# A change to a kernel

A Trainium2 kernel in Tile. Each change is traced through the code before it is run; then its result is given, and at the end why.

## The inputs

From the reference program:

~~~python
D_MODEL = 1024
BATCH = 1
SEQ = 2048
DEPTH = 1
D_MIX = 2 * D_MODEL
D_ATT = D_MIX // 2
ATT_HEAD_DIM = 64
ATT_HEADS = D_ATT // ATT_HEAD_DIM
ATT_STEPS = 128
DILATIONS = (1, 4, 16)
D_SSM = D_MIX - D_ATT
SSM_HEAD_DIM = 64
SSM_HEADS = D_SSM // SSM_HEAD_DIM
SSM_GROUPS = 2
SSM_STATE = 128
CONV_WIDTH = 4
CHUNK = 128
D_CONV = D_SSM + 2 * SSM_GROUPS * SSM_STATE
D_IN_PROJ = 4 * D_ATT + D_SSM + D_CONV + SSM_HEADS
SPLITS = (D_ATT, 2 * D_ATT, 3 * D_ATT, 4 * D_ATT, 4 * D_ATT + D_SSM, 4 * D_ATT + D_SSM + D_CONV)
NORM_EPS = 1e-5
kernel_name = 'hybrid_dilated_attn_ssd_block'
_drawn_inputs = setup_inputs
def setup_inputs(seed: int = 0) -> dict:
    key = jax.random.key(seed)
    ks = jax.random.split(key, 14)
    beta = (8.0 * DEPTH) ** -0.25
    f32 = jnp.float32
    x = jax.random.normal(ks[0], (BATCH, SEQ, D_MODEL), f32)
    col_scale = np.ones((D_IN_PROJ,), np.float32)
    col_scale[2 * D_ATT:3 * D_ATT] = beta
    col_scale[4 * D_ATT + D_SSM:4 * D_ATT + 2 * D_SSM] = beta
    w_in = jax.random.normal(ks[1], (DEPTH, D_MODEL, D_IN_PROJ), f32) * (D_MODEL ** -0.5) * jnp.asarray(col_scale)
    conv_w = jax.random.normal(ks[2], (DEPTH, CONV_WIDTH, D_CONV), f32) * (CONV_WIDTH ** -0.5)
    conv_b = 0.02 * jax.random.normal(ks[3], (DEPTH, D_CONV), f32)
    dt0 = jnp.exp(jax.random.uniform(ks[4], (DEPTH, SSM_HEADS), f32, math.log(1e-3), math.log(1e-1)))
    dt_bias = dt0 + jnp.log(-jnp.expm1(-dt0))
    a_log = jnp.log(jax.random.uniform(ks[5], (DEPTH, SSM_HEADS), f32, 1.0, 16.0))
    d_skip = 1.0 + 0.1 * jax.random.normal(ks[6], (DEPTH, SSM_HEADS), f32)
    att_norm_g = 1.0 + 0.1 * jax.random.normal(ks[7], (DEPTH, D_ATT), f32)
    ssm_norm_g = 1.0 + 0.1 * jax.random.normal(ks[8], (DEPTH, D_SSM), f32)
    w_out = jax.random.normal(ks[9], (DEPTH, D_MIX, D_MODEL), f32) * (D_MIX ** -0.5) * beta
    ln_g = 1.0 + 0.1 * jax.random.normal(ks[10], (DEPTH, D_MODEL), f32)
    ln_b = 0.02 * jax.random.normal(ks[11], (DEPTH, D_MODEL), f32)
    return {'x': x, 'w_in': w_in, 'conv_w': conv_w, 'conv_b': conv_b, 'dt_bias': dt_bias,
            'a_log': a_log, 'd_skip': d_skip, 'att_norm_g': att_norm_g, 'ssm_norm_g': ssm_norm_g,
            'w_out': w_out, 'ln_g': ln_g, 'ln_b': ln_b}
def setup_inputs(seed=0):
    import zlib
    import numpy as np
    out = dict(_drawn_inputs(seed))
    spreads = {}
    factors = {'conv_b': 3.806, 'ln_b': 2.849, 'd_skip': 2.683}
    for name, (base, spread) in spreads.items():
        noise = np.random.default_rng([zlib.crc32(name.encode()), seed]).standard_normal(out[name].shape)
        drawn = base * np.exp(spread * noise) if base else spread * noise
        out[name] = __import__('jax').numpy.asarray(drawn.astype(out[name].dtype))
    for name, factor in factors.items():
        out[name] = (out[name] * factor).astype(out[name].dtype)
    return out
~~~

## The kernel

This version passes the check below. Parts that the changes do not touch are left out, as marked.

~~~python
from contextlib import ExitStack
import numpy as np
import concourse.bass as bass
import concourse.tile as tile
from concourse import mybir
from concourse._compat import with_exitstack
F32 = mybir.dt.float32
F32R = mybir.dt.float32r
AF = mybir.ActivationFunctionType
OP = mybir.AluOpType
PSUM = bass.MemoryType.PSUM
DRAM = bass.MemoryType.DRAM
S = 2048
D = 1024
NR = 16
NJ = 128
# ... lines 17 to 22 left out
def hybrid_layer(ctx, tc, xb, xc, w52, wv, wdt, convw, convb, dtb, alog, dskp, gcol, wout,
                 lng, lnb, tabs, cst, out):
    nc = tc.nc
    def dap(t, off, ap):
        return bass.AP(tensor=t.tensor, offset=t.offset + off, ap=ap)
    ORDER = [*range(8, 16), *range(8)]
    consts = ctx.enter_context(tc.tile_pool(name="consts", bufs=1))
    dram = ctx.enter_context(tc.tile_pool(name="scr", bufs=1, space=DRAM))
    def dtile(name, shape):
        return dram.tile(shape, F32, name=name, tag=name)
# ... lines 33 to 35 left out
    d_v = [dtile(f"d_v{d}", [16, 128, D]) for d in range(2)]
# ... lines 37 to 49 left out
    ident = consts.tile([128, 128], F32, name="ident")
    one = consts.tile([128, 1], F32, name="one")
# ... lines 52 to 56 left out
    with ExitStack() as c1:
        pp = c1.enter_context(tc.tile_pool(name="pp", bufs=5, space=PSUM))
        ss = c1.enter_context(tc.tile_pool(name="ss", bufs=3, space=PSUM))
        tp = c1.enter_context(tc.tile_pool(name="tp", bufs=1, reuse_waits="tile"))
        T = {}
        def home(nm, x, dt=F32R):
            return tp.tile([128, 4, 512], dt, name=f"T{nm}{x}")
        wp = c1.enter_context(tc.tile_pool(name="wp", bufs=1, reuse_waits="tile"))
        ev = c1.enter_context(tc.tile_pool(name="ev", bufs=6, reuse_waits="tile"))
        late = c1.enter_context(tc.tile_pool(name="late", bufs=1))
# ... lines 67 to 74 left out
        class Tokens:
# ... lines 76 to 98 left out
            def at(self, nm, s):
                return self.r["X"][s.start] if nm == "X" else self.r[nm][:, s]
# ... lines 101 to 133 left out
        def column_load(q, ct0, ct1, queue, part=False):
            def load(nm, ct, h):
                q[nm] = wp.tile([128, 4, 128], F32, name="wr", bufs=7)
                queue.dma_start(q[nm], w52[ct][:, 4 * h:4 * h + 4, :])
            def first():
                if not part:
                    q["S1"] = wp.tile([128, 4, 128], F32, name="wr", bufs=7)
                load("A11", ct0, 0)
            steps = [first, lambda: load("A12", ct0, 1), lambda: load("A22", ct1, 1)]
            return steps if part else steps + [lambda: load("A21", ct1, 0)]
        def wide_load(q, s, pool):
            def load(nm, queue, ks=(0, 1, 2, 3)):
                ci, kh = int(nm[1]) - 1, int(nm[2]) - 1
                if ks[0] == 0:
                    q[nm] = pool.tile([128, 4, 256], F32, name=nm) if nm != "A12" else wp.tile([128, 4, 256], F32, name="w4")
# ... lines 149 to 186 left out
        def column_reload(W, u, q):
            def step(i):
# ... lines 189 to 191 left out
                else:
                    nm = {0: "A11", 2: "A12", 5: "A22"}[i]
# ... lines 194 to 204 left out
        def products(W, fin, to=None):
            def mm(ps, i, start=True):
                w, (th, tl) = W[i], T[LEFT[i]]
                for k in range(4):
                    nc.tensor.matmul(ps, w[:, 0, k], th[:, k], start=start and k == 0, stop=False,
                                     skip_group_check=not start)
                    nc.tensor.matmul(ps, w[:, 0, k], tl[:, k], start=False, stop=False,
                                     skip_group_check=not start)
                    nc.tensor.matmul(ps, w[:, 1, k], th[:, k], start=False, stop=(k == 3),
                                     skip_group_check=not start)
# ... lines 215 to 221 left out
            pa, pd, pc, pb = [pp.tile([128, 512], F32, name="pp") for _ in range(4)]
# ... lines 223 to 244 left out
        def wide_products(W, fin, ramp=False, more=lambda nm: None):
            def mm(ps, i, start=True):
                w, (th, tl) = W[i], T[LEFT[i]]
                order = [(r, k) for r in range(4) for k in range(4)]
                if ramp and i < 4:
                    order.sort(key=lambda x: x[1])
                for r, k in order:
                    o, t = ps[r // 2][:, 256 * (r % 2):256 * (r % 2) + 256], slice(r * NJ, r * NJ + NJ)
                    for j in range(3):
                        nc.tensor.matmul(o, (th, tl)[j == 1][:, k, t], w[:, int(j == 2), k],
                                         start=start and r % 2 == k == j == 0, stop=(k == 3 and j == 2),
                                         skip_group_check=True)
                return ps
# ... lines 258 to 263 left out
            pa, pc = t[0::2], t[1::2]
            def first():
                p5.extend(both(mm(pc, 1)))
                more("T1")
                flush()
# ... lines 269 to 299 left out
        def steps_of(p, pool, wd):
# ... lines 301 to 313 left out
            def turn():
# ... lines 315 to 319 left out
                add = lambda o, a, b: nc.vector.tensor_tensor(o, a, b, op=OP.add)
# ... lines 321 to 330 left out
        def wout_load(pool, j):
            e, hf = j // 2, j % 2
# ... lines 333 to 374 left out
        def conv_steps(U, i):
            acc, out = {}, []
            def first(c):
                acc[c] = ss.tile([128, 512], F32, name="ss")
                nc.scalar.activation(acc[c], U[:, 4 * c:4 * c + 4, :].rearrange("p s j -> p (s j)"), AF.Copy,
                                     scale=cw[:, i, 0:1])
# ... lines 381 to 407 left out
        def decays(dp):
# ... lines 409 to 448 left out
            pc = ss.tile([128, 512], F32, name="ss")
# ... lines 450 to 452 left out
            cs = late.tile([128, 16, 16], F32, name="wdr")
# ... lines 454 to 459 left out
            for i in range(2):
                nc.tensor.transpose(pt2[:, i * 128:(i + 1) * 128],
                                    cs.rearrange("p n h -> p (n h)")[:, i * 128:(i + 1) * 128], ident)
            cst2 = dp.tile([128, 2, 128], F32, name="cst2")
            nc.vector.tensor_copy(cst2, pt2[:, 0:256].rearrange("p (i l) -> p i l", l=128))
            nc.sync.dma_start(dap(d_cs, 0, [[128, 128], [128 * 128, 2], [1, 128]]), cst2)
        def copy_v(s, b):
            o = (b % 4 * 512 + b // 4 * 16) * D + 512 * s
            nc.gpsimd.dma_start(dap(d_v[1], b * 128 * D + 512 * s, [[16 * D, 8], [D, 16], [1, 512]]),
                                dap(d_v[0], o, [[64 * D, 8], [D, 16], [1, 512]]))
# ... lines 470 to 479 left out
        def ssd_decay(A):
            n, g = A["n"], A["g"]
            A["csb"] = csb = sd.tile([128, 8, 128], F32, name="csb", bufs=1)
            nc.scalar.dma_start(csb, dap(d_cs, (n * 16 + g * 8) * 128, [[0, 128], [128, 8], [1, 128]]))
        def ssd1(A):
            n, g, xs, bc, csb = [A[k] for k in ("n", "g", "xs", "bc", "csb")]
            px = ss.tile([128, 512], F32, name="ss")
            for c in range(4):
                nc.tensor.transpose(px[:, c * 128:(c + 1) * 128], xs[:, c, :], ident)
# ... lines 489 to 491 left out
            nc.tensor.transpose(pb[:, 0:128], bc[:, 0, :], ident)
            nc.tensor.matmul(pb[:, 128:256], bc[:, 0, :], bc[:, 1, :], start=True, stop=True)
            if n < 15:
                A["bs"] = bs = [sd.tile([128, 128], F32R, name=f"bs{p}", bufs=b) for p, b in (("h", 2), ("l", 1))]
                nc.scalar.copy(bs[0], pb[:, 0:128])
# ... lines 497 to 499 left out
            for h in range(8):
                nc.scalar.activation(mt[:, h, :], csb[:, h, :], AF.Relu, scale=-1.0,
                                     bias=cs[:, n, 8 * g + h:8 * g + h + 1])
        def ssd2(A):
# ... lines 504 to 509 left out
            if n < 15:
                A["xds"] = xds = [sd.tile([128, 512], F32R, name=f"xde{p}") for p in "hl"]
                nc.scalar.copy(xds[0], A["xde"])
# ... lines 513 to 544 left out
        def ssd5(A):
            n, g, xd, zt = [A[k] for k in ("n", "g", "xd", "zt")]
            if n < 15:
                bs, xds = A["bs"], A["xds"]
                pst = ss.tile([128, 512], F32, name="ss")
                for i, (a, b) in enumerate(((0, 0), (0, 1), (1, 0))):
# ... lines 551 to 572 left out
        def ssd_plan():
            nonlocal sd, H
            cps.close()
            sd = c1.enter_context(tc.tile_pool(name="sd", bufs=1, side="right", reuse_waits="tile"))
# ... lines 577 to 579 left out
            for i, at in enumerate(spots):
                n0 = at - count[0]
# ... lines 582 to 592 left out
        def ask(m, n, queue):
# ... lines 594 to 596 left out
            if kind == "v":
                if n == 1 and ph == 1 and i == 1:
                    f = wide_load(Q.setdefault(m + 1, {}), i, vr)
                    for t, nm in ((0, "A11"), (0, "A21"), (1, "A22"), (1, "A12")):
                        after(t, lambda nm=nm: f(nm, queue))
# ... lines 602 to 606 left out
            for t, f in zip(times, column_load(Q.setdefault(m + n, {}), ct, ct + 1, queue, ph == 2)):
# ... lines 608 to 631 left out
        with tc.manual_schedule(engines={E.PE, E.DVE, E.Activation, E.Pool}):
# ... lines 633 to 658 left out
            nc.scalar.copy(wdr[:, :, 0:16], wdraw)
# ... lines 660 to 662 left out
            nc.sync.dma_start(ident, cst[:, 0:128])
# ... lines 664 to 674 left out
            cs = None
            een = late.tile([128, 15, 16], F32, name="een")
            dec = late.tile([128, 15, 16], F32, name="dec")
            first = [("S1", "A21", "A22", OP.add), ("T1r", (0, 1)), (1, "S1"), ("T1r", (2, 3)), ("T1",),
                     ("S1", "S1", "A11"), ("T2r", (0, 1)), (3, "S1"), ("T2r", (2, 3))]
            for t, fs in enumerate((first, [("T2",)], [("B22",), ("A12", "A12", "S1"), ("T3r",), (4, "A12")],
# ... lines 681 to 689 left out
            for m, (ph, (kind, i)) in enumerate(jobs):
                p = ph % 2
                if m + 1 < len(jobs):
                    prepare(m)
                    if jobs[m + 1][0] != ph:
                        tok = Tokens(jobs[m + 1][0] % 2)
                        for t, nm in ((0, "R12"), (1, "R11"), (3, "R22"), (5, "R21")):
                            after(t, lambda nm=nm, k=tok: k.load(nm, nc.gpsimd))
# ... lines 698 to 702 left out
                if kind == "v":
# ... lines 704 to 711 left out
                    more = lambda nm, m=m, dt=dt: [dt[0](n) for n in MORE.get(m, {}).get(nm, ())]
# ... lines 713 to 749 left out
    with ExitStack() as c2:
        qk = [c2.enter_context(tc.tile_pool(name=f"qk{i}", bufs=1, side="right", reuse_waits="tile")) for i in range(2)]
        stp = c2.enter_context(tc.tile_pool(name="stp", bufs=2, side="right", reuse_waits="tile"))
        cm_ = c2.enter_context(tc.tile_pool(name="cm", bufs=1, side="right", reuse_waits="tile"))
        psN = c2.enter_context(tc.tile_pool(name="psN", bufs=1, space=PSUM, reuse_waits="tile"))
        io = c2.enter_context(tc.tile_pool(name="io", bufs=1, reuse_waits="tile"))
        psS = c2.enter_context(tc.tile_pool(name="psS", bufs=4, space=PSUM, reuse_waits="tile"))
        psT = c2.enter_context(tc.tile_pool(name="psT", bufs=2, space=PSUM, reuse_waits="tile"))
# ... lines 758 to 764 stand in the diff
            t = qk[A["pr"] % 2].tile([128, NR, NJ], F32, name=x)
            nc.gpsimd.dma_start(f2(t), (d_q if x == "q" else d_k)[A["pr"]])
            A[x] = {0: t} if x == "q" else t
        def load_tab(A, d, queue=nc.sync):
            pr = A["pr"]
# ... lines 770 to 784 stand in the diff
                c = kh * 16 + blk
            elif d == 1:
                c = 64 + blk // 4 * 16 + kh * 4 + blk % 4
            else:
                c = 128 + kh * 16 + blk
            return A["st"][:, c:c + 1]
        def first(d, qd, b):
            return d == 0 or qd == 0 and (d == 1 or b == 0)
        def permute(A, d):
            src, t = A["q"][0], io.tile([128, 16, 128], F32, name="ex", bufs=3)
            A["q"][d] = t
            for i in range(4):
                if d == 1:
                    for a in range(2):
                        nc.gpsimd.tensor_copy(
                            t.rearrange("p (n b) (a s j) -> p b a n s j", b=4, a=2, s=4)[:, i, a],
                            src.rearrange("p (b s) (n a j) -> p b a n s j", b=4, n=4, a=2)[:, i, a])
                else:
                    nc.gpsimd.tensor_copy(
# ... lines 804 to 833 stand in the diff
                    t = tab[:, h, 0:128] if cs.stop - cs.start == 128 else tab[:, h, 128:320]
                    nc.vector.tensor_tensor_reduce(P[:, h, cs], sp[h][:, cs], t, -0.125, 3.0e38, OP.add, OP.min,
                                                   accum_out=stat(A, 0, d, h, blk))
            return P
        def exponentials(A, d, qd, half, P, h):
            for i in range(2):
                blk, cs = 4 * qd + 2 * i + half, cols(d, qd, half, i)
                p = P[:, h, cs]
                nc.scalar.activation(p, p, AF.Exp, bias=stat(A, 0, d, h, blk), scale=-1.0,
                                     accum_out=stat(A, 1, d, h, blk))
        def warm(A):
            ps = psT.tile([128, 512], F32, name="T")
            x = A["k"]
            for n in range(2):
                nc.tensor.matmul(ps, x[:, 0, :], x[:, 4:8, :].rearrange("p r j -> p (r j)"), start=True, stop=True)
        def transposes(d, qd, half, P):
# ... lines 850 to 867 stand in the diff
            if half == 0:
# ... lines 869 to 898 stand in the diff
                    if d == 0:
# ... lines 900 to 911 stand in the diff
            ps = psT.tile([128, 512], F32, name="T")
            nc.tensor.transpose(ps[0:w, 0:128], st[:, 128 * part:128 * part + w], ident)
            t = cm_.tile([128, 128], F32, name="sT", bufs=1)
            rows, j = ((slice(64, 128), 16), (slice(0, 64), 4))[part]
            if part == 0:
                nc.scalar.copy(t[0:64], ps[0:64, 0:128])
            nc.scalar.copy(t[rows].rearrange("p (r a j) -> p a r j", a=2, j=j),
                           ps[rows, 0:128].rearrange("p (a r j) -> p a r j", a=2, j=j))
            if part == 0:
                nc.sync.dma_start(dap(dst, 0, [[128, 64], [1, 128]]), t[0:64])
                for n in range(4):
                    nc.sync.dma_start(dap(dst, 4 * S + 32 * n, [[512, 16], [128, 4], [1, 32]]),
                                      t[64 + 16 * n:80 + 16 * n].rearrange("b (s j) -> b s j", j=32))
            else:
                for kh in range(4):
                    nc.sync.dma_start(dap(dst, (8 + kh) * S, [[8, 16], [128, 16], [1, 8]]),
                                      t[16 * kh:16 * kh + 16].rearrange("b (r j) -> b r j", j=8))
        def gather(A):
            cm = A["cm"] = cm_.tile([128, 3, 2, 32], F32, name="cm")
            (nc.gpsimd if A["pr"] == 7 else nc.sync).dma_start(cm, dap(d_st[A["pr"]], 0, [[32, 128], [2 * S, 6], [1, 32]]))
        def weights(A, part):
            m_, s_ = A["cm"][:, :, 0], A["cm"][:, :, 1]
            eng = nc.vector if A["pr"] == 7 else nc.gpsimd
            if part == 0:
                mm = A["mm"] = cm_.tile([128, 32], F32, name="mm")
                nc.vector.tensor_tensor(mm, m_[:, 0], m_[:, 1], op=OP.min)
                nc.vector.tensor_tensor(mm, mm, m_[:, 2], op=OP.min)
                eng.tensor_tensor(m_, mm[:, None, :].to_broadcast([128, 3, 32]), m_, op=OP.subtract)
            mm = A["mm"]
            if part == 1:
                nc.scalar.activation(m_, m_, AF.Exp)
                eng.tensor_tensor(s_, s_, m_, op=OP.mult)
                eng.tensor_tensor(mm, s_[:, 0], s_[:, 1], op=OP.add)
                eng.tensor_tensor(mm, mm, s_[:, 2], op=OP.add)
            if part == 2:
                nc.vector.reciprocal(mm, mm)
                eng.tensor_tensor(m_, m_, mm[:, None, :].to_broadcast([128, 3, 32]), op=OP.mult)
                nc.sync.dma_start(dap(d_wd[A["pr"]], 0, [[32, 128], [2 * S, 3], [1, 32]]), m_)
        def broadcast(A, d):
            wb = A["w", d] = cm_.tile([128, NR, NJ], F32, name="wb", bufs=3)
            if d and A["pr"] < 7:
                nc.vector.memset(wb[:, 0, 0:1], 0.0)
            for h in range(2):
                nc.sync.dma_start(f2(wb[64 * h:64 * h + 64]), dap(d_wd[A["pr"]], (d * 2 + h) * S, [[0, 64], [1, S]]))
        def load_z(A):
            A["zt"] = cm_.tile([128, NR, NJ], F32, name="wb", bufs=3)
            nc.sync.dma_start(f2(A["zt"]), d_za[A["pr"]])
        def keep_u(A, queue):
            queue.dma_start(dap(d_ua, A["pr"] * 128, [[7 * 128, 128], [128 * 7 * 128, 16], [1, 128]]),
                            A["u"].rearrange("p (n t) -> p n t", t=128))
        def combine(A, k):
# ... lines 963 to 967 left out
            if k in (0, 1, 3):
# ... lines 969 to 971 left out
                wb = A["wb"] = A.pop(("w", d))
                eng.tensor_tensor(wb, A["num"][d], wb, op=OP.mult)
                if k == 0:
                    A["acc"] = wb
            elif k < 5:
                eng.tensor_tensor(A["wb"], A["wb"], A["acc"], op=OP.add)
                A["acc"] = A["wb"]
            elif last:
                for i in range(4):
                    u7.append(io.tile([128, 2, 2, 128], F32, name="PT", bufs=4).rearrange("p a b t -> p (a b) t"))
                    eng.tensor_tensor(u7[i].rearrange("p n (r j) -> p r n j", j=8), pv(A["acc"])[:, :, 4 * i:4 * i + 4],
                                      pv(zt7)[:, :, 4 * i:4 * i + 4], op=OP.mult)
            else:
                zt = A["zt"]
                u = f2(cm_.tile([128, NR, NJ], F32, name="wb", bufs=3))
                eng.tensor_tensor(pu(u), pv(A["acc"]), pv(zt), op=OP.mult)
                A["u"] = u
        ring = {"ex": (io, 3), "v": (io, 3), "vs": (io, 3), "num": (cm_, 6), "wb": (cm_, 3)}
# ... lines 990 to 994 left out
        def load_w(e, hf, name=None, queue=nc.gpsimd):
            if name:
                W[e] = big(name).rearrange("p (a c) -> p a c", a=2)
            s = slice(0, D) if hf is None else slice(hf * 512, hf * 512 + 512)
            queue.dma_start(W[e][:, :, s], d_wo[e][:, :, s])
        def row():
            return f2(io.tile([128, 2, 512], F32, name="P", bufs=3))
        def part(t, a):
            return t[:, a * D:a * D + D].rearrange("p (c t) -> p c t", t=128)
        def fetch_raw(n, br, u=None):
            u = raw[n, br] = (row() if u is None else u).rearrange("p (c t) -> p c t", t=128)
            queue = nc.gpsimd if (n, br) in ((0, 0), (1, 0)) else nc.sync
            if br:
                for g in range(2):
                    queue.dma_start(u[:, 4 * g:4 * g + 4], d_us[g][n])
            else:
                queue.dma_start(u[:, 0:7], d_ua[n])
        def split(n, br, cs=slice(0, 8), parts=(0, 1)):
# ... lines 1013 to 1015 left out
            if not br and cs.stop == 8:
                nc.vector.tensor_copy(u[:, 7, :], u7[n // 4][:, n % 4])
            if 0 in parts:
                nc.scalar.copy(part(t, 0)[:, cs], u[:, cs])
            if 1 in parts:
                (nc.gpsimd if (n, br) == (0, 1) else nc.vector).tensor_tensor(
                    part(t, 1)[:, cs], u[:, cs], part(t, 0)[:, cs].bitcast(F32), op=OP.subtract)
        def squares(n, br):
# ... lines 1024 to 1026 left out
            sr[n, br] = f2(io.tile([128, 2, 128], F32, name=tbs[0], bufs=1))[:, 0:128]
            nc.vector.tensor_reduce(sr[n, br], u.rearrange("p c t -> p t c"), axis=mybir.AxisListType.X, op=OP.add)
        def residual(n):
            o = O[n] = os_[n // 2][:, n % 2 * D:n % 2 * D + D] if n < 4 else O.pop(n - 4)
# ... lines 1031 to 1034 left out
        banks = [("S", psS), ("S", psS), ("S", psS), ("S", psS), ("T", psT), ("T", psT)]
        pns = ["N0", "N1"]
        def product(n, br, hf):
            t = SP[n, br]
            uh, ul = part(t, 0), part(t, 1)
            s = slice(hf * 512, hf * 512 + 512)
# ... lines 1041 to 1048 left out
            if hf:
# ... lines 1050 to 1055 left out
            nc.scalar.activation(r, pn[:, 0:1], AF.Sqrt, bias=epst, scale=1.0 / D)
            nc.vector.reciprocal(r, r)
            return ps
        def add(n, br, hf, ps):
            r, o = small[:, 8 * n + br:8 * n + br + 1], O[n][:, hf * 512:hf * 512 + 512]
            nc.vector.scalar_tensor_tensor(o, ps, r, o, op0=OP.mult, op1=OP.add)
        def norm(n):
            o = O[n]
            stt = small[:, 128 + 12 * (n % 2):140 + 12 * (n % 2)].rearrange("p (h c) -> p h c", h=2)
            for hf in range(2):
                nc.vector.bn_stats(stt[:, hf], o[:, hf * 512:hf * 512 + 512])
# ... lines 1067 to 1071 left out
            rows = out[n * 128:(n + 1) * 128]
            if n == 15:
                for s in (slice(0, 512), slice(512, D)):
# ... lines 1075 to 1077 left out
                    nc.sync.dma_start(rows[:, s], o[:, s])
                return
            nc.vector.tensor_scalar(o, o, mv[:, 0:1], sd_, op0=OP.subtract, op1=OP.mult)
            nc.gpsimd.tensor_tensor(o, o, lg, op=OP.mult)
            nc.gpsimd.tensor_tensor(o, o, lb, op=OP.add)
            nc.sync.dma_start(rows, o)
        O = {}
# ... lines 1085 to 1094 stand in the diff
        E = mybir.EngineType
        with tc.manual_schedule(engines={E.PE, E.DVE, E.Activation, E.Pool, E.SP}):
            for i in range(len(todo) + TA + 1):
                if i < len(todo):
                    pr, d, qd, half = todo[i]
                    if i == 0:
                        pairs[0] = load_pair(0)
                        load_tab(pairs[0], 0, nc.gpsimd)
                        load_x(pairs[0], "q")
                        load_x(pairs[0], "k")
# ... lines 1105 to 1113 stand in the diff
                    P = pts[i] = scores(pairs[pr], d, qd, half)
                    unit = lambda h, A=pairs[pr], u=(d, qd, half), P=P: exponentials(A, *u, P, h)
                    unit(0)
                    split_ = i > TA and todo[i - TA - 1][1] == 0 and todo[i - TA - 1][3] == 1
                    if not split_:
                        unit(1)
                    if i < 4:
                        warm(pairs[0])
                if 0 <= i - TA < len(todo):
                    pr, d, qd, half = todo[i - TA]
                    pts[i - TA] = transposes(d, qd, half, pts[i - TA])
                if i > TA:
                    pr, d, qd, half = todo[i - TA - 1]
                    values(pairs[pr], d, qd, half, pts.pop(i - TA - 1))
                    if i < len(todo) and split_:
                        unit(1)
                    if (d, qd, half) == (1, 3, 1):
                        statistics(pairs[pr], 0)
                    if (d, qd, half) == (2, 3, 1):
                        if pr < 7:
                            load_tab(pairs[pr + 1], 1)
# ... lines 1135 to 1151 stand in the diff
                    if pr and at in ((0, 3, 0), (1, 0, 1), (1, 2, 0)):
                        broadcast(pairs[pr - 1], d + (at == (1, 2, 0)))
                    if pr < 7 and at == (1, 1, 1):
                        load_tab(pairs[pr + 1], 0)
                    if pr and at == (2, 0, 0):
                        load_z(pairs[pr - 1])
                    if pr == 7 and at in ((2, 0, 1), (2, 1, 0)):
                        split(0, 1, slice(4 * qd, 4 * qd + 4), (0,))
                    if pr == 7 and at == (2, 1, 0):
                        split(0, 1, parts=(1,))
                    if at in STEPS:
                        k, x, nx, *dd = STEPS[at]
                        if pr and k is not None:
# ... lines 1165 to 1179 stand in the diff
                    if at == (1, 2, 0):
                        X = big("ex", F32)
                        for j in range(2):
                            fetch_raw(j, 1, X[:, j * D:j * D + D])
        with tc.manual_schedule(engines={E.PE, E.DVE, E.Activation, E.Pool}):
            A = pairs[7]
            small = stp.tile([128, 192], F32, name="st")
            os_.append(X)
            free.append(big("ex"))
# ... lines 1189 to 1194 left out
            items = [(4 * j + k, hf) for j in range(2) for k, hf in
                     ((0, 0), (1, 0), (2, 0), (0, 1), (1, 1), (2, 1), (3, 0), (3, 1))]
            items += [(k, hf) for k in range(8, 32) for hf in range(2)]
# ... lines 1198 to 1200 left out
            for i, (k, hf) in enumerate(items):
                n, br = ops[k]
                ps = product(n, br, hf)
                adds.append((n, br, hf, ps))
                if i == 2:
# ... lines 1206 to 1211 left out
                    load_w(0, 0, "num")
# ... lines 1213 to 1218 left out
                if br == 0 and hf:
                    norm(n)
                if i in splits:
# ... lines 1222 to 1230 left out
                    if i == 0:
                        keep_u(pairs[6], nc.scalar)
# ... lines 1233 to 1238 left out
                if i == 3:
                    fetch_raw(0, 0)
                    for j in range(2, 4):
                        scaled(j)
                    for j in range(3, 6):
                        combine(A, j)
# ... lines 1245 to 1252 stand in the diff
                        load_w(e, 1)
                    lgb = big("wb", F32)
                    lg, lb = lgb[:, 0:D], lgb[:, D:2 * D]
                    nc.sync.dma_start(lg, dap(lng, 0, [[0, 128], [1, D]]))
                    nc.sync.dma_start(lb, dap(lnb, 0, [[0, 128], [1, D]]))
                    split(0, 0)
# ... lines 1259 to 1262 left out
def _tables():
# ... lines 1264 to 1266 left out
    def fill(lo, qpos, kpos, dil):
        steps = qpos - kpos
        ok = (steps >= 0) & (steps <= 128)
        for h in range(16):
            t[h, :, lo:lo + steps.shape[1]] = np.where(ok, np.float32(-8.0) * slopes[h] * (steps * dil).astype(np.float32),
                                                       np.float32(-8.0 * BIG))
    fill(0, p[:, None], p[None, :], 16)
    c = np.arange(192)
    for lo, dil, within, kw in ((128, 4, 4 * (p % 16) + p % 64 // 16, 16 * (p % 64 // 16) + 4 * (p % 4) + p % 16 // 4),
                                (448, 1, 16 * (p % 4) + np.array(RR)[p % 64 // 4],
# ... lines 1277 to 1283 stand in the diff
    c = np.zeros((128, 256), np.float32)
    p = np.arange(128)
    tl = 16 * (p % 8) + np.array(RR)[p // 8]
    c[:, 0:128] = np.eye(128)
    c[:, 128:256] = tl[:, None] <= tl[None, :]
    return c
def _arrays(x, w_in, conv_w, conv_b, dt_bias, a_log, d_skip, att_norm_g, ssm_norm_g, w_out, ln_g, ln_b):
    A = {}
# ... lines 1292 to 1300 left out
    A["convb"] = conv_b[0].reshape(12, 128).T
    A["dtb"] = np.broadcast_to(dt_bias[0], (128, 16))
    A["alog"] = np.broadcast_to(a_log[0], (128, 16))
    A["dskp"] = np.repeat(d_skip[0].reshape(8, 2).T, 64, axis=0)
    A["gcol"] = np.concatenate([att_norm_g[0], ssm_norm_g[0]]).reshape(16, 128).T
# ... lines 1306 to 1311 left out
def kernel(**inputs):
# ... lines 1313 to 1316 left out
    args = [nc.dram_tensor(n, a.shape, mybir.dt.from_np(a.dtype), kind="ExternalInput").ap()
            for n, a in arrays.items()]
    args.append(nc.dram_tensor("out_0_dram", (S, D), F32, kind="ExternalOutput").ap())
# ... lines 1320 to 1324 left out
~~~

## The check

Each version is built for the chip and then run in the instruction-level simulator with its race detector on. The run must end, and the outputs must be finite and agree with the reference within bounds. A version can fail by a data race, a semaphore race, a deadlock, NaN or inf, wrong values, a read of memory that it has not written, or a refusal by the build. The simulator fills memory that was never written with NaN and refuses most reads of bytes that still belong to an earlier tile. Tile gives a tile its slot at its first write; tiles of one tag take their slots in the order in which the code first writes them, while other ready work may be reordered; a deadlock over slots is found when the kernel is built.

## Change 1, to the kernel above

~~~diff
--- before.py
+++ after.py
@@ -758,7 +758,7 @@
         f2 = lambda a: a.rearrange("p r j -> p (r j)")
         f4 = lambda a: a.rearrange("p a b j -> p (a b j)")
         def load_pair(pr):
-            A = {"pr": pr, "num": [], "tab": {}, "v": {}, "vs": {}}
+            A = {"pr": pr, "num": [], "tab": {}, "v": {}}
             A["st"] = stp.tile([128, 192], F32, name="st")
             return A
         def load_x(A, x):
@@ -770,15 +770,14 @@
             tb = A["tab"][d] = io.tile([128, 2, (128, 320, 320)[d]], F32, name=f"tb{d}", bufs=1)
             c0 = (0, 128, 448)[d]
             queue.dma_start(tb, tabs[2 * pr:2 * pr + 2, :, c0:c0 + tb.shape[2]].rearrange("h p c -> p h c"))
-        def load_v(A, x, d, queue=nc.gpsimd):
-            o, t, c0 = int(x == "vs"), io.tile([128, 16, 128], F32, name=x, bufs=3), A["pr"] * 128
-            A[x][d] = t
+        def load_v(A, d, queue=nc.gpsimd):
+            t, c0 = io.tile([128, 16, 128], F32, name="v", bufs=3), A["pr"] * 128
+            A["v"][d] = t
             if d == 0:
                 for j in range(4):
-                    nc.gpsimd.dma_start(t[j:128:4], dap(d_v[0], j * D + c0, [[64 * D, 32], [4 * D, 16], [1, 128]]))
+                    queue.dma_start(t[j:128:4], dap(d_v[0], j * D + c0, [[64 * D, 32], [4 * D, 16], [1, 128]]))
             else:
-                queue.dma_start(t[:, 0:16 - o], dap(d_v[d % 2], 64 * o * D + c0,
-                                                        [[D, 128], [128 * D, 16 - o], [1, 128]]))
+                queue.dma_start(t, dap(d_v[d % 2], c0, [[D, 128], [128 * D, 16], [1, 128]]))
         def stat(A, k, d, h, blk):
             kh = 2 * k + h
             if d == 0:
@@ -804,30 +803,31 @@
                         t.rearrange("p n (a r j) -> p n a r j", a=2, j=4)[:, 4 * i:4 * i + 4],
                         src.rearrange("p r (n a j) -> p n a r j", a=2, j=4)[:, 4 * i:4 * i + 4])
         def cols(d, qd, half, i):
-            w = 128 if first(d, qd, 2 * i + half) else 192
-            return slice(384 - w, 384) if i else slice(0, w)
+            return slice(192 * i, 192 * i + (128 if first(d, qd, 2 * i + half) else 192))
         def keys(A, d, qd, bq, h, a):
             k, f = A["k"][64 * h:64 * h + 64], first(d, qd, bq)
             if d == 0:
-                return k[:, 4 * qd + bq, :]
+                return [(0, 128, k[:, 4 * qd + bq, :])]
             w = 16 if d == 1 else 4
             j = 2 * w * (qd if d == 1 else 4 * qd + bq)
-            lo, hi = (j, j + 2 * w) if f else (j + w * (a - 2), j + w * (a + 1))
-            k = k[:, 4 * bq:4 * bq + 4, lo:hi] if d == 1 else k[:, :, lo:hi]
-            return k.rearrange("p r (c j) -> p c r j", j=4)
+            parts = [(0, j, j + 2 * w)] if f else [(0, j, j + 2 * w), (128, j - w, j)] if a else [(0, j - 2 * w, j + w)]
+            at = lambda lo, hi: k[:, 4 * bq:4 * bq + 4, lo:hi] if d == 1 else k[:, :, lo:hi]
+            return [(c, c + 64 * (hi - lo) // w, at(lo, hi).rearrange("p r (c j) -> p c r j", j=4)) for c, lo, hi in parts]
         def scores(A, d, qd, half):
             P = io.tile([128, 2, 512], F32, name="P", bufs=3)
             tab = A["tab"][d]
             sp = [psS.tile([128, 512], F32, name="S") for h in range(2)]
             for i in range(2):
-                blk, cs = 4 * qd + 2 * i + half, cols(d, qd, half, i)
-                for h in range(2):
-                    for a in range(2):
-                        o, kv = sp[h][64 * a:64 * a + 64, cs], keys(A, d, qd, 2 * i + half, h, a)
-                        if d:
-                            o = o.rearrange("p (c r j) -> p c r j", r=kv.shape[2], j=4)
-                        nc.tensor.matmul(o, A["q"][d][64 * h:64 * h + 64, blk, 64 * a:64 * a + 64], kv,
-                                         start=True, stop=True)
+                blk = 4 * qd + 2 * i + half
+                for n in range(2):
+                    for h in range(2):
+                        for a in range(2):
+                            for c0, c1, kv in keys(A, d, qd, 2 * i + half, h, a)[n:n + 1]:
+                                o = sp[h][64 * a:64 * a + 64, 192 * i + c0:192 * i + c1]
+                                if d:
+                                    o = o.rearrange("p (c r j) -> p c r j", r=kv.shape[2], j=4)
+                                nc.tensor.matmul(o, A["q"][d][64 * h:64 * h + 64, blk, 64 * a:64 * a + 64], kv,
+                                                 start=True, stop=True)
             for h in range(2):
                 for i in range(2):
                     blk, cs = 4 * qd + 2 * i + half, cols(d, qd, half, i)
@@ -850,18 +850,21 @@
             tp = psT.tile([128, 2, 2, 128], F32, name="T")
             for h in range(2):
                 for i in range(2):
-                    nc.tensor.transpose(tp[:, h, i], P[:, h, 256 * i:256 * i + 128], ident)
+                    nc.tensor.transpose(tp[:, h, i], P[:, h, 192 * i:192 * i + 128], ident)
             pt = io.tile([128, 2, 2, 128], F32, name="PT", bufs=4)
             nc.vector.tensor_copy(pt, tp)
-            new = [i for i in range(2) if not first(d, qd, 2 * i + half)]
-            if not new:
+            new = slice(int(first(d, qd, half)), 2 - int(first(d, qd, 2 + half)))
+            if new.start >= new.stop:
                 return pt, None
-            tc_ = psT.tile([128, 2, 2, 128], F32, name="T")
+            tc_ = psT.tile([128, 2, 2, 64], F32, name="T")
             for h in range(2):
-                nc.tensor.transpose(tc_[:, 0, h], P[:, h, 128:256], ident)
-            pc = io.tile([128, 2, 128], F32, name="PC", bufs=2)
-            rows = slice(64 * new[0], 128)
-            nc.vector.tensor_copy(pc[rows], tc_[rows, 0])
+                for i in range(new.start, new.stop):
+                    for a in range(2):
+                        r = slice(64 * a, 64 * a + 64)
+                        nc.tensor.matmul(tc_[r, h, i], P[r, h, 192 * i + 128:192 * i + 192], ident[r, r],
+                                         start=True, stop=True)
+            pc = io.tile([128, 2, 2, 64], F32, name="PC", bufs=2)
+            nc.vector.tensor_copy(pc[:, :, new], tc_[:, :, new])
             return pt, pc
         def values(A, d, qd, half, pts):
             pt, pc = pts
@@ -869,30 +872,33 @@
                 if qd == 0:
                     A["num"].append(cm_.tile([128, NR, NJ], F32, name="num", bufs=6))
                 A["N"] = [psN.tile([128, 512], F32, name=f"N{i}") for i in range(2)]
-            num, v, vs = A["num"][d], A["v"][d], A["vs"].get(d)
+            num, v = A["num"][d], A["v"][d]
             at = lambda bq: 4 * bq + qd if d == 1 else 4 * qd + bq
-            out = lambda i, h, lo, hi: A["N"][i][64 * h:64 * h + 64, 128 * half + lo:128 * half + hi]
+            def out(i, h, a=None):
+                if d == 0:
+                    return A["N"][i][64 * h:64 * h + 64, 128 * half:128 * half + 128]
+                c = 64 * (2 * i + half)
+                return A["N"][a][64 * h:64 * h + 64, c:c + 64]
             def mm(o, l, r, start):
                 nc.tensor.matmul(o, l, r, start=start, stop=True, skip_group_check=True)
             for i in range(2):
                 m = at(2 * i + half)
+                if d == 0:
+                    for h in range(2):
+                        mm(out(i, h), v[:, m, 64 * h:64 * h + 64], pt[:, h, i], half == 0)
+                    continue
+                f = first(d, qd, 2 * i + half)
+                for a in range(2):
+                    for h in range(2):
+                        mm(out(i, h, a), v[:, m if f else m - 1 + a, 64 * h:64 * h + 64],
+                           pt[:, h, i, 64 * a:64 * a + 64], half == i == 0)
+            for i in range(2):
                 if first(d, qd, 2 * i + half):
-                    for h in range(2):
-                        mm(out(i, h, 0, 128), v[:, m, 64 * h:64 * h + 64], pt[:, h, i], half == 0)
                     continue
                 for a in range(2):
                     for h in range(2):
-                        w = (v, vs)[a != i][:, m - (a == i == 0 or a != i), 64 * h:64 * h + 64]
-                        mm(out(i, h, 64 * a, 64 * a + 64), w, pt[:, h, i, 64 * a:64 * a + 64], half == 0 and a == 0)
-            for a in range(2):
-                for i in range(2):
-                    m, rows = at(2 * i + half), slice(64 * i, 64 * i + 64)
-                    if first(d, qd, 2 * i + half):
-                        continue
-                    for h in range(2):
-                        w = v[rows, m - i] if a == i else vs[rows, m - 2 * i]
-                        mm(out(i, h, 64 * a, 64 * a + 64), w[:, 64 * h:64 * h + 64],
-                           pc[rows, h, 64 * a:64 * a + 64], False)
+                        r = slice(64 * a, 64 * a + 64)
+                        mm(out(i, h, a), v[r, at(2 * i + half) - a, 64 * h:64 * h + 64], pc[r, h, i], False)
             if half == 1:
                 for i in range(2):
                     nm = A["N"][i][:, 0:256]
@@ -900,12 +906,11 @@
                         copy = nc.vector.tensor_copy if i else nc.scalar.copy
                         copy(f2(num[:, 4 * qd + 2 * i:4 * qd + 2 * i + 2, :]), nm)
                     elif d == 1:
-                        o = num.rearrange("p (b s) (n a j) -> p n b a s j", b=4, a=2, j=16)[:, qd, 2 * i:2 * i + 2]
-                        nc.scalar.copy(o, nm.rearrange("p (b a s j) -> p b a s j", b=2, a=2, s=4))
+                        o = num.rearrange("p (b s) (n a j) -> p n a b s j", b=4, a=2, j=16)[:, qd, i]
+                        nc.scalar.copy(o, nm.rearrange("p (b s j) -> p b s j", b=4, s=4))
                     else:
-                        j = 8 * (4 * qd + 2 * i)
-                        nc.scalar.copy(num[:, :, j:j + 16].rearrange("p r (n j) -> p n r j", j=4),
-                                       nm.rearrange("p (n r j) -> p n r j", r=16, j=4))
+                        o = num[:, :, 32 * qd:32 * qd + 32].rearrange("p r (b a j) -> p a r b j", a=2, j=4)[:, i]
+                        nc.scalar.copy(o, nm.rearrange("p (b r j) -> p r b j", r=16, j=4))
         def statistics(A, part):
             pr, st, dst = A["pr"], A["st"], d_st[A["pr"]]
             w = (128, 64)[part]
@@ -1085,10 +1090,10 @@
         pairs = {}
         STEPS = {(1, 0, 0): (0, "q", 1),
                  (1, 1, 0): (1, "k", 1), (1, 2, 0): (2, "v", 1, 0), (1, 3, 0): (3, None, 0), (2, 0, 0): (None, "v", 1, 1),
-                 (2, 1, 0): (4, "vs", 1, 1), (2, 2, 0): (5, None, 0)}
-        LOADS = {(1, 0, 0): ((8, None, "k_0"),), (1, 1, 0): ((9, None, "q_0"),), (1, 2, 0): ((11, None, "vs"),),
-                 (1, 3, 0): ((12, 0, "q_1"), (13, 0, "v")), (2, 1, 0): ((10, None, "ex"),),
-                 (2, 2, 0): ((14, 0, "v"), (15, 0, "vs"))}
+                 (2, 1, 0): (4, None, 0), (2, 2, 0): (5, None, 0)}
+        LOADS = {(5, 2, 1, 0): ((8, None, "vs"),), (6, 0, 1, 0): ((9, None, "vs"),), (6, 2, 1, 0): ((10, None, "vs"),),
+                 (7, 1, 0, 0): ((11, None, "k_0"),), (7, 1, 1, 0): ((12, None, "q_0"),), (7, 1, 3, 0): ((13, None, "q_1"),),
+                 (7, 2, 0, 0): ((14, 0, "v"),), (7, 2, 1, 0): ((15, 0, "v"),), (7, 2, 2, 0): ((2, 0, "ex"),)}
         todo = [(pr, d, qd, half) for pr in range(8) for d in range(3) for qd in range(4) for half in range(2)]
         pts = {}
         TA = 2
@@ -1105,9 +1110,7 @@
                         for k in range(3):
                             if k:
                                 load_tab(pairs[0], k, nc.gpsimd)
-                            load_v(pairs[0], "v", k)
-                            if k:
-                                load_v(pairs[0], "vs", k)
+                            load_v(pairs[0], k)
                         permute(pairs[0], 1)
                     if (d, qd, half) == (0, 0, 0):
                         permute(pairs[pr], 2)
@@ -1135,17 +1138,16 @@
                         statistics(pairs[pr], 1)
                         gather(pairs[pr])
                         if pr == 7:
-                            for e in range(12, 16):
+                            for e in (14, 15):
                                 load_w(e, 1)
                     at = d, qd, half
                     if at == (0, 0, 0) and pr < 7:
                         pairs[pr + 1] = load_pair(pr + 1)
                     if at == (0, 0, 0) and pr:
-                        load_v(pairs[pr], "v", 2, nc.sync)
-                        load_v(pairs[pr], "vs", 2, nc.sync)
+                        load_v(pairs[pr], 2, nc.sync)
                     if pr and at == (0, 2, 0):
                         load_tab(pairs[pr], 2)
-                    if pr > 1 and at == (1, 0, 0):
+                    if pr > 1 and at == (0, 0, 1):
                         keep_u(pairs[pr - 2], nc.sync)
                     if pr and at in ((0, 2, 0), (0, 2, 1), (0, 3, 0)):
                         weights(pairs[pr - 1], 2 * qd + half - 4)
@@ -1165,15 +1167,16 @@
                             combine(pairs[pr - 1], k)
                         if x and pr + nx < 8 and (pr or nx):
                             if dd:
-                                load_v(pairs[pr + nx], x, dd[0])
+                                load_v(pairs[pr + nx], dd[0])
                             else:
                                 load_x(pairs[pr + nx], x)
                     if at == (2, 2, 0) and pr < 7:
                         permute(pairs[pr + 1], 1)
+                    if not half:
+                        for e, hf, name in LOADS.get((pr, d, qd, 0), ()):
+                            load_w(e, hf, name)
                     if pr < 7:
                         continue
-                    for e, hf, name in LOADS.get(at, ()):
-                        load_w(e, hf, name)
                     if at == (2, 0, 0):
                         zt7 = cm_.tile([128, NR, NJ], F32, name="num", bufs=6)
                         free += [big("num"), big("num")]
@@ -1245,8 +1248,9 @@
                         if j < 5:
                             add(*adds.pop(0))
                 if i == 4:
-                    for e, name in enumerate(("num", "vs", "v", "wb", "num", "wb", "num")):
-                        load_w(1 + e, 0, name)
+                    for e, name in enumerate(("num", None, "v", "wb", "num", "wb", "num")):
+                        if name:
+                            load_w(1 + e, 0, name)
                         if e == 2:
                             fetch_raw(1, 0)
                     for e in range(8):
@@ -1277,7 +1281,7 @@
                                  16 * (p % 4) + np.array(RR)[p % 64 // 4])):
         q = 64 * (p // 64) + within
         fill(lo, q[:, None], 64 * (p // 64)[None, :] + kw[None, :], dil)
-        k = 64 * (p[:, None] // 64 + c[None, :] // 64 - 2) + kw[c % 64][None, :]
+        k = 64 * (p[:, None] // 64 + (c[None, :] // 64 + p[:, None] // 64) % 3 - 2) + kw[c % 64][None, :]
         fill(lo + 128, q[:, None], k, dil)
     return t
 def _consts():
~~~

### Trace

1. The hunks, in order.
   - `load_pair` drops `"vs"`, and `load_v` loses its `x` argument and the shifted copy.
   - `cols` and `keys` move block i to columns 192i and split the keys of query half a=1.
   - `scores` gains a loop over `n` and writes PSUM tag "S".
   - `transposes` builds the 64-wide remainder by matmuls into tag "T", and `pc` becomes [128,2,2,64].
   - `values` indexes `N` by query half a when d>0, and the evacuation is rearranged.
   - `STEPS`, `LOADS`, the `load_v` calls, the `load_w(e, 1)` range and the time of `keep_u` change.
   - The W[2] load moves to "ex".
   - The host table rotates its columns.

2. `keys`, d=1 (w=16), qd=1, bq=0: j=32.
   - a=0 gives (0, 0, 48), so c1=64·48/16=192.
   - a=1 gives (0, 32, 64) to columns 0:128 and (128, 16, 32) to 128:192.
   - For d=2 (w=4), block 5 has j=40: a=0 takes 32:44, which is 3·16·4=192 elements; a=1 takes 40:48 and 36:40.
   - The output view uses r=4 or 16 and j=4: 64/16=4 and 64/64=1 groups, matching kv.
   - A first block has one part of 128 columns. No index is negative, because a non-first j is at least 2w.

3. Does the table follow the rotation? The key group is `(c//64 + p//64) % 3 - 2 + p//64`.
   - Rows a=0 give -2, -1, 0.
   - Rows a=1 give 0, 1, -1.
   - With j as group 0, step 2 orders the keys -2, -1, 0 for a=0 and 0, 1, -1 for a=1. They agree.
   - The width stays 128+192=320, and `within` and `kw` are unchanged.

4. `scores` and PSUM bits. Both `n` trips use start=True into one bank on disjoint columns. The Trainium skill's PSUM page says the first matmul of a group clears the bits over the bank and quadrants, not the data. Nothing accumulates here, so the first part survives the second. i=1 ends at 384 of 512. Row group h writes only `sp[h]`, its own bank. `tensor_tensor_reduce` reads `cs`, which is 128 wide for a first block and 192 otherwise, all of it written for both a. The unwritten gap 128:192 of a first block is not in `cs`.

5. `transposes`: is any unwritten byte read? Main blocks read P columns 0:128 and 192:320, always written.
   - `new` for d=0 is slice(1,1), which returns; d=1, qd=0 does the same.
   - d=2, qd=0, half=0 gives slice(1,2); later units give slice(0,2).
   - The remainder reads 192i+128:192i+192 for i in `new` only, and the copy takes the same `new`. `values` reads `pc[r, h, i]` only for non-first i.
   - `ident[r, r]` is a 64×64 identity with the same start partition as P's rows. The output `tc_[r, h, i]` is P transposed, keys on partitions 64a on.
   - The `pc` slot is 2·2·64·4=1024 bytes, as 2·128·4 was; `tc_` is 1 KiB within one bank.

6. Do two row tiles collide in `tc_`? a=0 uses rows 0:64 and writes partitions 0:64; a=1 uses rows 64:128 and writes 64:128, in one bank. The PSUM page records the measured error for different row tiles in one bank × quadrant. Quadrants 0-1 and 2-3 are disjoint here. A vendor sentence on the same page speaks of the whole bank, so a checker that counts by bank alone could object; by the measured rule it closes. This stays the riskiest new access.

7. `values`, which V rows?
   - For a=0, columns 0:128 are groups -2 and -1, the whole block m-1: `v[:, m - 1 + 0]`.
   - For a=1 they are groups 0 and 1, block m: `m - 1 + 1`.
   - The remainder for a=0 is group 0, rows 0:64 of block m: `at - 0`. For a=1 it is group -1, rows 64:128 of m-1: `at - 1`.
   - For d=1, m=4bq+qd, so m-1 keeps the residue bq with qd≥1. Every index holds, and `vs` is no longer needed.

8. Accumulation bits of `N`, d>0. `half == i == 0` is true once per a and h, on bank N[a], partitions 64h. It clears that half before any other write. Columns 64(2i+half) are 0, 128, then 64, 192: each first write meets a clear bit and overwrites. The remainder loop follows all of that unit's main writes and adds where bits are set. No second start destroys a partial sum. Row tile a of the remainder writes bank N[a] alone, so those two row tiles use different banks. For d=0, N[i] starts at half 0 and columns 128:256 overwrite at half 1.

9. Evacuation reads N[a][:, 0:256], whose column 64·bq holds half a of block bq.
   - d=1: `p n a b s j` at [qd, a] gives b=4, s=4, j=16, 256 elements, with nm as (b s j).
   - d=2: 32 columns as b=4, a=2, j=4 at a give [r, b, j], against nm (b r j).
   - Both match the query order that the former code evacuated.

10. Slots of "v" (3). Pair 7 takes d0, d1, d2; W14 at (7,2,0,0) takes d0's slot, W15 at (7,2,1,0) takes d1's, and W3 after the loop takes d2's. Each `load_w` stands after the `values` calls that end those readers, so no wait points forward.

11. Slots of the other tags.
    - "vs" (3) holds W8, W9, W10 and nothing else; pair 5 finds them empty, and W[2] no longer asks for a fourth.
    - "ex": pair 7's d1 and d2, X, then W2 at (7,2,2,0) in d1's slot, then `free.append(big("ex"))` in d2's. The old W10 held the same place in this order.
    - k_0 and q_0 belong to pair 6, finished by (7,1,0,0). q_1 is last read by d=0 scores and the permutes, before (7,1,3,0).

12. Is each weight complete? 8 to 13 load whole; 14 and 15 load half 0 and then half 1 at (2,3,1); 2 loads half 0 and gets half 1 from `for e in range(8)`; the others keep their names. `d_wo` is read earlier than before, at pair 5, but its preparation belongs to the first context, which closes before pair 0. Those lines are left out.

13. `keep_u` at (0,0,1) of pair pr reads `u` of pair pr-2, made by `combine` at (2,2,0) of pair pr-1: already traced. Its "wb" slot is next wanted by the third broadcast, at (1,2,0), so storing earlier only frees it sooner. `STEPS[(2,1,0)]` = (4, None, 0) unpacks and skips the load.

14. Forecast: indices, table, bits and slots agree throughout. The riskiest access is the pair of row tiles in `tc_`, closed by `r` selecting disjoint quadrants for output and input alike. A pass is expected, with a bank conflict as the residual risk.

Verdict before the run: it passes the check (chance of passing: 80 in 100).

### Result

The version passed the check. It also gave the right result on a Trainium2 chip.

## Why change 1 passed

A near version failed with a data race:

~~~text
PsumBankConflict: PSUM bank conflict (core 0): PE WRITE(N1_11523) and the earlier PE WRITE(N1_11523) both use PSUM bank 1, partitions 0-31, and nothing orders them: the earlier instruction is PE instruction #6025 and engine PE is only synchronized with PE instructions through #5990. PSUM collision: two Tensor Engine matmuls from different row tiles (stationary operands at SBUF partitions 64 and 0, tiling mode 64x64) write the same PSUM bank quadrant (partitions 0-63 and 0-63) without ordering. The PE array runs different row tiles of one tiling mode concurrently; on trn2 this is NRT error 1004 (PSUM_COLLISION) at 4 or more fp32 columns per matmul and silently wrong sums at 1-2 columns.
[cut]
~~~

From that version to this one:

~~~diff
--- before.py
+++ after.py
@@ -875,25 +875,29 @@
             num, v = A["num"][d], A["v"][d]
             at = lambda bq: 4 * bq + qd if d == 1 else 4 * qd + bq
-            out = lambda i, h, lo, hi: A["N"][i][64 * h:64 * h + 64, 128 * half + lo:128 * half + hi]
+            def out(i, h, a=None):
+                if d == 0:
+                    return A["N"][i][64 * h:64 * h + 64, 128 * half:128 * half + 128]
+                c = 64 * (2 * i + half)
+                return A["N"][a][64 * h:64 * h + 64, c:c + 64]
             def mm(o, l, r, start):
                 nc.tensor.matmul(o, l, r, start=start, stop=True, skip_group_check=True)
             for i in range(2):
                 m = at(2 * i + half)
+                if d == 0:
+                    for h in range(2):
+                        mm(out(i, h), v[:, m, 64 * h:64 * h + 64], pt[:, h, i], half == 0)
+                    continue
+                f = first(d, qd, 2 * i + half)
+                for a in range(2):
+                    for h in range(2):
+                        mm(out(i, h, a), v[:, m if f else m - 1 + a, 64 * h:64 * h + 64],
+                           pt[:, h, i, 64 * a:64 * a + 64], half == i == 0)
+            for i in range(2):
                 if first(d, qd, 2 * i + half):
-                    for h in range(2):
-                        mm(out(i, h, 0, 128), v[:, m, 64 * h:64 * h + 64], pt[:, h, i], half == 0)
                     continue
                 for a in range(2):
                     for h in range(2):
-                        mm(out(i, h, 64 * a, 64 * a + 64), v[:, m - 1 + a, 64 * h:64 * h + 64],
-                           pt[:, h, i, 64 * a:64 * a + 64], half == 0 and a == 0)
-            for b in range(2):
-                for a in range(2):
-                    i, rows = a ^ b, slice(64 * a, 64 * a + 64)
-                    if first(d, qd, 2 * i + half):
-                        continue
-                    for h in range(2):
-                        mm(out(i, h, 64 * a, 64 * a + 64), v[rows, at(2 * i + half) - a, 64 * h:64 * h + 64],
-                           pc[rows, h, i], False)
+                        r = slice(64 * a, 64 * a + 64)
+                        mm(out(i, h, a), v[r, at(2 * i + half) - a, 64 * h:64 * h + 64], pc[r, h, i], False)
             if half == 1:
                 for i in range(2):
@@ -903,10 +907,9 @@
                         copy(f2(num[:, 4 * qd + 2 * i:4 * qd + 2 * i + 2, :]), nm)
                     elif d == 1:
-                        o = num.rearrange("p (b s) (n a j) -> p n b a s j", b=4, a=2, j=16)[:, qd, 2 * i:2 * i + 2]
-                        nc.scalar.copy(o, nm.rearrange("p (b a s j) -> p b a s j", b=2, a=2, s=4))
+                        o = num.rearrange("p (b s) (n a j) -> p n a b s j", b=4, a=2, j=16)[:, qd, i]
+                        nc.scalar.copy(o, nm.rearrange("p (b s j) -> p b s j", b=4, s=4))
                     else:
-                        j = 8 * (4 * qd + 2 * i)
-                        nc.scalar.copy(num[:, :, j:j + 16].rearrange("p r (n j) -> p n r j", j=4),
-                                       nm.rearrange("p (n r j) -> p n r j", r=16, j=4))
+                        o = num[:, :, 32 * qd:32 * qd + 32].rearrange("p r (b a j) -> p a r b j", a=2, j=4)[:, i]
+                        nc.scalar.copy(o, nm.rearrange("p (b r j) -> p r b j", r=16, j=4))
         def statistics(A, part):
             pr, st, dst = A["pr"], A["st"], d_st[A["pr"]]
~~~

The weak point is the 64-row remainder matmul in `values`: two row tiles, `v[r, ...]` with `r` at 0 and at 64, may run at once and must not write one bank quadrant. The Trainium skill's PSUM page states this rule for different row tiles of one tiling mode, and the message repeats it.

In the near version `out` picked the bank by `i`, and `i, rows = a ^ b, slice(64 * a, 64 * a + 64)` sent both row tiles to each bank. At b=0, a=1 rows 64:128 go to `N[1]`; at b=1, a=0 rows 0:64 go to `N[1]` too. For h=0 both cover partitions 0-63. That is likely the reported pair, as bank N1, partitions 0-63 and stationary starts 64 and 0 all fit. `N[1]` is also where the two tiles first meet; `N[0]` gets its second tile only at b=1, a=1.

Here `return A["N"][a][64 * h:64 * h + 64, c:c + 64]` ties the bank to the row tile, so tile a writes only `N[a]`, and the evacuation `[:, qd, i]` and `a r b j` views follow. The kernel before change 1 was protected likewise: `rows` was `slice(64 * i, 64 * i + 64)` and the bank was `N[i]`.

The trace in hindsight. The forecast was right. Step 8 decided it: "Row tile a of the remainder writes bank N[a] alone, so those two row tiles use different banks." That is exactly what the near version lacked.



Step 6's doubt about `tc_` is settled: its row tiles share a bank but write partitions 0:64 and 64:128. The checker, whose message speaks of a bank quadrant, accepted them, and the chip run gave the right result. Step 12 rested on left-out lines for the preparation of `d_wo`, and step 11 for `big`.

To carry over. When a change splits a contraction into 64-row matmuls that accumulate in PSUM, list for each row tile the bank and quadrants it writes, and check that no two row tiles of that tiling mode meet in one bank quadrant unordered.
